# A change to a kernel

A Trainium2 kernel in raw Bass. Each change is traced through the code before it is run; then its result is given, and at the end why.

## The inputs

From the reference program:

~~~python
D_MODEL = 1024
BATCH = 1
SEQ = 256
DEPTH = 1
FOX_HEADS = 8
FOX_HEAD_DIM = 128
FOX_WIDTH = FOX_HEADS * FOX_HEAD_DIM
FOX_BLOCK = 128
GDN_HEADS = 8
GDN_HEAD_K = 128
GDN_HEAD_V = 128
GDN_K_WIDTH = GDN_HEADS * GDN_HEAD_K
GDN_V_WIDTH = GDN_HEADS * GDN_HEAD_V
GDN_CONV = 4
GDN_CONV_CH = 2 * GDN_K_WIDTH + GDN_V_WIDTH
GDN_CHUNK = 64
D_FF = 2816
FFN_CONV = 3
EPS = 1e-6
IN_SIZES = (FOX_WIDTH, FOX_WIDTH, FOX_WIDTH, FOX_HEADS,
            GDN_K_WIDTH, GDN_K_WIDTH, GDN_V_WIDTH, GDN_HEADS, GDN_HEADS, GDN_V_WIDTH,
            D_MODEL, D_MODEL)
D_IN = sum(IN_SIZES)
DEPTH_2 = 4
N_MIXERS = 3
D_FF_2 = 4 * D_MODEL
RMS_EPS = 1e-6
Q_BLOCK = 128
N_BUCKETS = 32
MAX_DISTANCE = 128
N_BIAS_HEADS = 16
A_HEADS = 16
A_HEAD_DIM = 64
IDX_HEADS = 8
IDX_DIM = 64
TOPK_MAX = 256
A_IN = A_HEADS * A_HEAD_DIM + 2 * A_HEAD_DIM + IDX_HEADS * IDX_DIM + IDX_DIM + IDX_HEADS
B_HEADS = 16
B_KV_HEADS = 4
B_HEAD_DIM = 64
WINDOW = 128
C_HEADS = 16
C_Q_RANK = 256
C_KV_RANK = 128
def setup_inputs(seed=0):
    out = dict(first_inputs(seed))
    for name, value in second_inputs(seed + 1).items():
        if name != "x":
            out[name + "_2"] = value
    return out
def setup_inputs(seed=0):
    import zlib
    import numpy as np
    out = dict(_drawn_inputs(seed))
    spreads = {}
    factors = {'a_q_gain_2': 8.0,
     'a_k_gain_2': 8.0,
     'b_q_gain_2': 8.0,
     'b_k_gain_2': 8.0,
     'c_q_a_gain_2': 8.0,
     'c_kv_a_gain_2': 7.903,
     'c_q_gain_2': 8.0,
     'c_k_gain_2': 8.0}
    for name, (base, spread) in spreads.items():
        noise = np.random.default_rng([zlib.crc32(name.encode()), seed]).standard_normal(out[name].shape)
        drawn = base * np.exp(spread * noise) if base else spread * noise
        out[name] = __import__('jax').numpy.asarray(drawn.astype(out[name].dtype))
    for name, factor in factors.items():
        out[name] = (out[name] * factor).astype(out[name].dtype)
    return out
~~~

## The kernel

This version passes the check below. Parts that the changes do not touch are left out, as marked.

~~~python
from contextlib import ExitStack
import numpy as np
import concourse.bass as bass
from concourse import mybir
P = 128
F32 = mybir.dt.float32
F32R = mybir.dt.float32r
I32 = mybir.dt.int32
ALU = mybir.AluOpType
ACT = mybir.ActivationFunctionType
AX = mybir.AxisListType.X
S = 256
# ... lines 13 to 16 left out
RAW, SPL = 8, 4
CHUNK = 1024
# ... lines 19 to 24 left out
AH = 16
# ... lines 26 to 44 left out
def build(nc, x, norm_mix, w_in, fox_f_bias, gdn_conv_w, gdn_a_log, gdn_dt_bias, gdn_norm,
# ... lines 46 to 52 left out
    with ctx:
# ... lines 54 to 64 left out
        raw = sb("raw", [P, RAW, CHUNK])
        wh = sb("wh", [P, SPL, CHUNK], F32R)
        wl = sb("wl", [P, SPL, CHUNK], F32R)
# ... lines 68 to 203 left out
        layer_blocks = []
        for layer in range(layers):
            kind, n = layer % 3, layer // 3
            b = {}
            if kind == 0:
# ... lines 209 to 215 left out
            elif kind == 1:
# ... lines 217 to 227 left out
            layer_blocks.append(b)
            it_ffn.append(add_ffn(layer + 1))
        arrive, total = [], [0] * RAW
        for c, ch in enumerate(chunks):
            total[c % RAW] += 16 * len(ch.pieces)
            arrive.append(total[c % RAW])
        def gid(it):
            return items[it][3]
        def raw_in(c):
            return sem(f"raw_in_{c % RAW}")
        def raw_view(c, w=None):
            ch = chunks[c]
            return raw[:, c % RAW, 0:ch.nk * ch.w].rearrange("p (k n) -> p k n", k=ch.nk)
        def size(c):
            return chunks[c].nk * chunks[c].w
        high_done = sem("high_done")
        split_done = sem("split_done")
# ... lines 245 to 261 left out
        for layer in range(layers):
# ... lines 263 to 266 left out
        for layer in range(layers):
# ... lines 268 to 336 left out
        PAIRS = AH // 2
# ... lines 338 to 426 left out
        def ready(engine, n, half=1):
# ... lines 428 to 437 left out
            else:
                layer = t_ffn.index(n)
                evacuated(engine, (blk_wo if layer == 0 else layer_blocks[layer - 1]["out"])[half])
# ... lines 441 to 443 left out
        def item_chunks(it):
            kind, c0 = items[it][0:2]
            return range(c0, c0 + (len(items[it][2]) if kind == "block" else 4))
        def accumulated(engine, it):
            kind, c0 = items[it][0:2]
            engine.wait_ge(spl_free, c0 + (len(items[it][2]) if kind == "block" else 8 * items[it][3]))
# ... lines 450 to 552 left out
        def gates_end_dve(dve, V, link):
            e = ge[:, :, 0:16]
            link(V.scalar_tensor_tensor(e, gu[:, :, 0:16], 1.0, e, ALU.subtract, ALU.subtract))
# ... lines 556 to 558 left out
            link(V.tensor_tensor(e, gl, e, ALU.subtract))
            V.scalar_tensor_tensor(lf, gx[:, :, 0:8], 0.0, ge[:, :, 0:8], ALU.min, ALU.subtract)
# ... lines 561 to 575 left out
        def delta_rule_dve(dve, V, link, conv_tap):
# ... lines 577 to 585 left out
            def first_inverse(g):
                upto(dve, "bt_done", g + 1)
                V.tensor_tensor(unit(TT)[:, 4 * g:4 * g + 4, :], eye,
                                (up if g < 2 else tpb)(g % 2).rearrange("p (u s) -> p u s", s=P), ALU.subtract)
                V.tensor_tensor(unit(TI)[:, 4 * g:4 * g + 4, :], eye,
                                first_b(g).rearrange("p (u s) -> p u s", s=P), ALU.subtract)                 .then_inc(sem("t_upd"), 1)
# ... lines 592 to 620 left out
            for level in range(1, 7):
                for g in range(4):
                    upto(dve, "ix_done", 4 * (level - 1) + g + 1)
                    upto(dve, "t_upd", 4 * level - 3 + g)
                    last = V.tensor_tensor(group(TT, g), group(TT, g), acc(2 * (g % 2)), ALU.subtract)
                    if level < 6:
                        last = V.tensor_tensor(group(TI, g), group(TI, g), acc(2 * (g % 2) + 1), ALU.subtract)
# ... lines 628 to 659 left out
            last.then_inc(sem("qn_done"), 1)
        def short_dve(dve, V, link, b, ahead, rests, layer):
            kind, lb = layer % 3, layer // 3
            nk = 1 if kind == 0 else 4
            kv = slot(2, 256 if kind == 0 else 1024).rearrange("p (t n) -> p t n", t=NT)
            kiw = slot(2, 144, 256).rearrange("p (t n) -> p t n", t=NT)
            dup = slot(1, nk * 256, 1024).rearrange("p (t g d e) -> p t g d e", t=NT, g=nk, d=2) if kind == 0 else \
                slot(1, 1024).rearrange("p (t g d e) -> p t g d e", t=NT, g=nk, d=2)
            q0, q1 = b["q"]
            out0 = b["out"][0]
            kk = kv[:, :, 0:64 * nk].rearrange("p t (g e) -> p t g e", e=64)
            gk = g_ak + lb if kind == 0 else g_bk
            def key_sums():
                evacuated(dve, b["kv"])
                ksq = slot(1, 128, 1536) if kind == 0 else slot(1, 512, 1024)
                ksq = ksq.rearrange("p (t g e) -> p t g e", t=NT, g=nk)
                link(V.tensor_tensor(ksq, kk, kk, ALU.mult))
                link(V.tensor_reduce(hss[:, 32:32 + 2 * nk], ksq.rearrange("p t g e -> p (t g) e"), AX, ALU.add))
                nh = 32 + 2 * nk
                V.tensor_scalar(hss[:, 32:nh], hss[:, 32:nh], 1.0 / 64, EPS, ALU.mult, ALU.add)\
                 .then_inc(sem("hn_in"), 1)
            def key_copies():
                upto(dve, "hn_done", 3 * SI[layer] + 1)
                for t in range(NT):
                    for g in range(nk):
                        n = 32 + t * nk + g
                        last = V.tensor_scalar(dup[:, t, g, :, :],
                                               kk[:, t, g, :].unsqueeze(1).broadcast_to([P, 2, 64]),
                                               hss[:, n:n + 1], None, ALU.mult)
                last.then_inc(sem("prep_done"), 1)
            def index_sum(h):
                upto(dve, "ir_done", 8 * lb + h + 1)
                if h > 0:
                    upto(dve, "ia_done", 8 * lb + h)
                for t in range(NT):
                    cols = slice(0, P) if t == 0 else slice(P, 3 * P)
                    w = widx[:, 8 * t + h:8 * t + h + 1]
                    if h == 0:
                        last = V.tensor_scalar(SC[:, cols], LG[:, 0, cols], w, None, ALU.mult)
                    else:
                        last = V.scalar_tensor_tensor(SC[:, cols], LG[:, h % 2, cols], w, SC[:, cols],
                                                      ALU.mult, ALU.add)
                last.then_inc(sem("ia_done"), 1)
            def take_eight():
                for t in range(NT):
                    cols = slice(0, P) if t == 0 else slice(P, 3 * P)
                    last = V.max(max8[:, 8 * t:8 * t + 8], SC[:, cols])
                link(last)
                for t in range(NT):
                    cols = slice(0, P) if t == 0 else slice(P, 3 * P)
                    last = V.match_replace(SC[:, cols], max8[:, 8 * t:8 * t + 8], SC[:, cols], TAKEN)
                link(last)
            if kind == 0:
                ahead(b["kiw"])
                rests(b["kv"], 0, 1)
                rests(q0, 0, 2)
                evacuated(dve, b["kiw"])
                kid = slot(1, 256, 1280).rearrange("p (t d e) -> p t d e", t=NT, d=2)
                for t in range(NT):
                    V.tensor_copy(kid[:, t], kiw[:, t, 0:64].unsqueeze(1).broadcast_to([P, 2, 64]))
                V.tensor_scalar(widx.rearrange("p (t h) -> p t h", t=NT), kiw[:, :, 64:72], 8 ** -0.5, None,
                                ALU.mult).then_inc(sem("kid_done"), 1)
                rests(q0, 2, 3)
                upto(dve, "kit_ps", 2 * lb + 2)
                upto(dve, "bias_copied", lb + 1)
                V.tensor_copy(slot(3, S, S), acc(2, S)).then_inc(sem("kc_ps"), 1)
                key_sums()
                rests(q0, 3, 4)
                index_sum(0)
                index_sum(1)
                key_copies()
                rests(q1, 0, 1)
                index_sum(2)
                index_sum(3)
                rests(q1, 1, 2)
                index_sum(4)
                index_sum(5)
                rests(q1, 2, 3)
                index_sum(6)
                index_sum(7)
# ... lines 740 to 757 stand in the diff
                link(V.tensor_scalar(AM, SC, -2.0e38, NEG, ALU.is_gt, ALU.mult))
                V.tensor_tensor(AM, AM, cmask[:, :], ALU.add).then_inc(sem("am_ready"), 1)
            else:
                ahead(q0)
                key_sums()
                rests(q1, 0, 1)
                key_copies()
                rests(q1, 1, 2)
                upto(dve, "kt_ps", SI[layer] + 1)
                V.tensor_scalar(slot(3, 1024), TP[:, :], gains[:, gk:gk + 1], None, ALU.mult).then_inc(sem("kc_ps"), 1)
                rests(q1, 2, 4)
                half_sums_dve(dve, V, link, q0, 0)
                rests(out0, 0, 2)
                half_norm_dve(dve, V, layer, 0)
                rests(out0, 2, 3)
        def latent_dve(dve, V, link, b, ahead):
            ahead(b["lat"] + 1)
            evacuated(dve, b["lat"])
            csv = cs.rearrange("p (c t i) -> p c t i", c=2, t=NT)
            sin, cos = csv[:, 0], csv[:, 1]
            upto(dve, "cs_done", 1)
            kr = slot(6, 64).rearrange("p (t n) -> p t n", t=NT)
            k1 = slot(6, 128, 64).rearrange("p (a t i) -> p a t i", a=4, t=NT)
            krsq = slot(6, 64, 256).rearrange("p (t n) -> p t n", t=NT)
            krs = slot(6, 2, 384)
            V.tensor_tensor(krsq, LAT[:, :, 384:416], LAT[:, :, 384:416], ALU.mult)
            link(V.tensor_tensor(kr, LAT[:, :, 384:416], rc_ck[:, 64:96].unsqueeze(1).broadcast_to([P, NT, 32]),
                                 ALU.mult))
            V.tensor_reduce(krs, krsq, AX, ALU.add)
            V.tensor_tensor(k1[:, 0], kr[:, :, 0:16], cos, ALU.mult)
            V.tensor_tensor(k1[:, 1], kr[:, :, 16:32], sin, ALU.mult)
            V.tensor_tensor(k1[:, 2], kr[:, :, 16:32], cos, ALU.mult)
            link(V.tensor_tensor(k1[:, 3], kr[:, :, 0:16], sin, ALU.mult))
            V.tensor_tensor(ropek[:, :, 0:16], k1[:, 0], k1[:, 1], ALU.subtract)
            V.tensor_tensor(ropek[:, :, 16:32], k1[:, 2], k1[:, 3], ALU.add)
            upto(dve, "lh_done", 1)
            for k in range(3):
                gain = g_cq + k if k < 2 else g_ckv
                last = V.scalar_tensor_tensor(uTl[:, k, :], TP[:, k * S:(k + 1) * S], gains[:, gain:gain + 1],
                                              uTh[:, k, :].bitcast(F32), ALU.mult, ALU.subtract)
            last.then_inc(sem("ll_done"), 1)
            for it in b["q"] + b["kv"]:
                ahead(it + 1)
            for it in b["q"]:
                evacuated(dve, it)
            wide = lambda v: v.rearrange("p (n e) -> p n e", e=QK3)
            link(V.tensor_reduce(hss[:, 0:32], wide(W3), AX, ALU.add))
            V.tensor_scalar(hss[:, 0:32], hss[:, 0:32], 1.0 / QK3, EPS, ALU.mult, ALU.add).then_inc(sem("h3_in"), 1)
            for it in b["kv"]:
                evacuated(dve, it)
            knope = A[:, 7 * SLOT:9 * SLOT].rearrange("p (n e) -> p n e", e=P)[:, :, 0:64]
            link(V.tensor_reduce(hss[:, 32:64], KSQ, AX, ALU.add))
            for t in range(NT):
                last = V.tensor_scalar(hss[:, 32 + 16 * t:48 + 16 * t], hss[:, 32 + 16 * t:48 + 16 * t],
                                       krs[:, t:t + 1], None, ALU.add)
            link(last)
            V.tensor_scalar(hss[:, 32:64], hss[:, 32:64], 1.0 / QK3, EPS, ALU.mult, ALU.add).then_inc(sem("h3_in"), 1)
            upto(dve, "h3_done", 1)
            link(V.tensor_tensor(wide(Q3), wide(Q3), hss[:, 0:32].unsqueeze(2).broadcast_to([P, 32, QK3]), ALU.mult))
            link(V.tensor_tensor(wide(Q3)[:, :, 64:96], wide(Q3)[:, :, 64:96],
                                 rc_cq[:, 64:96].unsqueeze(1).broadcast_to([P, 32, 32]), ALU.mult))
            rot = slot(4).rearrange("p (a n i) -> p a n i", a=4, i=16)
            for t in range(NT):
                for a, (lo, f) in enumerate(((64, cos), (80, sin), (80, cos), (64, sin))):
                    last = V.tensor_tensor(rot[:, a, 16 * t:16 * t + 16, :], Q3v[:, t, :, lo:lo + 16],
                                           f[:, t, :].unsqueeze(1).broadcast_to([P, 16, 16]), ALU.mult)
            link(last)
            V.tensor_tensor(wide(Q3)[:, :, 64:80], rot[:, 0], rot[:, 1], ALU.subtract)
            V.tensor_tensor(wide(Q3)[:, :, 80:96], rot[:, 2], rot[:, 3], ALU.add).then_inc(sem("q3_ready"), 1)
            upto(dve, "h3_done", 2)
            upto(dve, "q3_done", 8)
            rk = hss[:, 32:64]
            V.tensor_tensor(wide(Q3)[:, :, 0:64], knope, rk.unsqueeze(2).broadcast_to([P, 32, 64]), ALU.mult)
            for t in range(NT):
                last = V.tensor_tensor(Q3v[:, t, :, 64:96], ropek[:, t, :].unsqueeze(1).broadcast_to([P, 16, 32]),
                                       rk[:, 16 * t:16 * t + 16].unsqueeze(2).broadcast_to([P, 16, 32]), ALU.mult)
            last.then_inc(sem("q3_ready"), 1)
        def gate_sums_pe(pe, M):
            upto(pe, "g_done", 1)
            upto(pe, "gains_done", 2)
# ... lines 838 to 969 left out
        def short_pe(pe, M, transposes, b, block_mm, layer):
            kind, lb = layer % 3, layer // 3
            q0, q1 = b["q"]
            if kind == 0:
# ... lines 974 to 1008 left out
                block_mm(q1, within=inside_q1)
                query_transposes_pe(pe, transposes, layer, 0)
                upto(pe, "kc_ps", KC[layer] + 2)
            else:
# ... lines 1013 to 1025 left out
                block_mm(q1, within=inside_q1)
# ... lines 1027 to 1050 left out
        def _(sp):
# ... lines 1052 to 1056 left out
            def load(c, j=None, it=0):
                if c >= RAW:
                    sp.wait_ge(split_done, c - RAW + 1 + (8 * it if j is not None else 0))
# ... lines 1060 to 1062 left out
            def ffn_load(c, f, up_, k, it):
                sp.wait_ge(split_done, it * 8 + (c - RAW + 1))
# ... lines 1065 to 1115 left out
        def _(act):
# ... lines 1117 to 1122 left out
            def high(c, it=None):
                if it is None:
                    act.wait_ge(raw_in(c), arrive[c])
                    if c >= SPL:
                        act.wait_ge(spl_free, c - SPL + 1)
                else:
                    act.wait_ge(raw_in(c), it * per_iteration(arrive, c) + arrive[c])
                    act.wait_ge(spl_free, it * 8 + (c - SPL + 1))
                A_(wh[:, c % SPL, 0:size(c)], raw[:, c % RAW, 0:size(c)], ACT.Copy).then_inc(high_done, 1)
            def ahead(it):
                if it < len(items):
                    cs_ = list(item_chunks(it))
# ... lines 1135 to 1145 left out
            def highs(it, lo, hi):
                for c in list(item_chunks(it))[lo:hi]:
# ... lines 1148 to 1211 left out
            def att_core(n, blocks, query_half):
                hb, pb = AH * n, PAIRS * n
                seg = LTS if att_list[n].get("sink") else LT
                for i in range(PAIRS + 3):
                    if i == HALF1_STEP[n % 3]:
                        query_half(1)
                    if i < PAIRS:
# ... lines 1219 to 1226 left out
                    if 2 <= i < PAIRS + 2:
# ... lines 1228 to 1235 left out
                    if n % 3 == 0 and PAIRS <= i < PAIRS + 2:
                        highs(blocks["out"][0], i - PAIRS + 2, i - PAIRS + 3)
# ... lines 1238 to 1416 left out
            for layer in range(layers):
                b, kind, lb = layer_blocks[layer], layer % 3, layer // 3
                if kind == 2:
                    latent_act(act, A_, link, b, read_block)
                else:
                    q0, q1 = b["q"]
                    gq = g_aq + lb if kind == 0 else g_bq
# ... lines 1424 to 1433 left out
                    if kind == 0:
# ... lines 1435 to 1456 left out
                        for h in range(8):
                            index_relu(h)
                            if h % 2:
                                highs(q1, h // 2, h // 2 + 1)
# ... lines 1461 to 1464 left out
                    else:
                        read_block(b["kv"], lambda t: slot(2, 1024)[:, t * COLS:(t + 1) * COLS], COLS, r_tok)
                        highs(q1, 0, 4)
# ... lines 1468 to 1472 left out
                att_core(layer, b, None if kind == 2 else query_half)
# ... lines 1474 to 1478 left out
        def _(pool):
# ... lines 1480 to 1521 left out
                pool.wait_ge(ss_done, q + 1)
                link(pool.tensor_scalar(r_sq, ss, 1.0 / D, EPS, ALU.mult, ALU.add))
                link(pool.tensor_tensor(r_sq, r_sq, mhalf[:, 0:NT], ALU.pow))
                pool.tensor_tensor(r_sq, r_sq, r_sq, ALU.mult).then_inc(r_done, 1)
            def rms_after_final(q):
                pool.wait_ge(ss_done, q + 1)
                link(pool.tensor_scalar(ss, ss, 1.0 / D, EPS, ALU.mult, ALU.add))
                link(pool.tensor_tensor(ss, ss, mhalf[:, 0:NT], ALU.pow))
                pool.tensor_tensor(r_tok, r_tok, ss, ALU.mult).then_inc(r_done, 1)
            rms(0)
            pool.wait_ge(sem("rel_built"), 1)
            pool.dma_start(bias_table, stage_bt).then_inc(sem("bias_out"), 16)
            for m in range(4):
                upto(pool, "nr_in", m + 1)
                part = nr[:, 8 * m:8 * m + 8]
                pool.tensor_tensor(part, part, mhalf[:, 0:8], ALU.pow).then_inc(sem("nr_done"), 1)
            idx = 0
            for level in range(7):
                for g in range(4):
                    if level == 0:
                        upto(pool, "aa_done", g + 1)
                    if idx >= 6:
                        upto(pool, "iu_done", idx - 5)
                    elif idx >= 4:
                        upto(pool, "t_upd", idx - 3)
                    pool.tensor_tensor((first_b(g) if level == 0 else Bm[:, g % 2, :]).rearrange("p (u s) -> p u s", s=P),
                                       unit(DA)[:, 4 * g:4 * g + 4, :],
                                       lvl[:, level, :].unsqueeze(1).broadcast_to([P, 4, P]),
                                       ALU.mult).then_inc(sem("b_done"), 1)
                    idx += 1
                if 1 <= level < 5:
                    g = level - 1
                    upto(pool, "at_done", g + 1)
                    v = unit(DT)[:, 4 * g:4 * g + 4, :]
                    pool.tensor_tensor(v, v, tri[:, :].unsqueeze(1).broadcast_to([P, 4, P]), ALU.mult)\
                        .then_inc(sem("am_done"), 1)
            for j in range(2):
                evacuated(pool, blk_gz[j])
            pool.tensor_tensor(GATE, GATE, rc_gdn.unsqueeze(1).broadcast_to([P, 16, P]), ALU.mult)\
                .then_inc(sem("gz_done"), 1)
            upto(pool, "oss_done", 1)
            link(pool.tensor_scalar(oss, oss, 1.0 / P, EPS, ALU.mult, ALU.add))
            pool.tensor_tensor(oss, oss, mhalf[:, 0:16], ALU.pow).then_inc(sem("ro_done"), 1)
            pool.wait_ge(t_ready, 1)
            for h in range(H1):
                if h >= 4:
                    pool.wait_ge(s_done, h - 3)
                for t in range(NT):
                    last = pool.tensor_scalar(LF[:, h % 4, t, :], sgt[:, :], lf[:, t, h:h + 1], None, ALU.mult)
                last.then_inc(lf_done, 1)
            def load_bias(n):
                skew = bass.AP(bias_table.tensor, 0, [[1, P], [3 * P, AH], [1, S]])
                pool.dma_start(A[:, 3 * SLOT:5 * SLOT].rearrange("p (h s) -> p h s", s=S), skew)\
                    .then_inc(sem("bias_in"), 16)
            pool.dma_start(Xv, x[0].rearrange("(t p) d -> p t d", p=P)).then_inc(sem("x_again"), 16)
            pool.wait_ge(t_split, 4 * t_y + 4)
            pool.wait_ge(sem("bias_out"), 16)
            load_bias(0)
            pool.dma_start(slot(2, D), norm_final.partition_broadcast(P)).then_inc(sem("nf_in"), 16)
            rms(1)
            rms(2)
            bm = 0
            for layer in range(layers):
                kind = layer % 3
                if layer == 0:
                    rms_after_final(rms_index(t_mix[0]))
                else:
                    rms(rms_index(t_mix[layer]))
                if kind == 2:
                    upto(pool, "ls_done", 1)
                    pool.tensor_scalar(lat_ss[:, 0:2], lat_ss[:, 0:2], 1.0 / 256, EPS, ALU.mult, ALU.add)
                    link(pool.tensor_scalar(lat_ss[:, 2:4], lat_ss[:, 2:4], 1.0 / 128, EPS, ALU.mult, ALU.add))
                    pool.tensor_tensor(lat_ss, lat_ss, mhalf[:, 0:4], ALU.pow).then_inc(sem("lr_done"), 1)
                    for n in range(2):
                        upto(pool, "h3_in", n + 1)
                        pool.tensor_tensor(hss[:, 32 * n:32 * n + 32], hss[:, 32 * n:32 * n + 32], mhalf[:, 0:32],
                                           ALU.pow).then_inc(sem("h3_done"), 1)
                else:
                    nh = 34 if kind == 0 else 40
                    def norm_power(n, lo, hi):
# ... lines 1602 to 1611 stand in the diff
                        upto(pool, "bias_copied", 1)
                        upto(pool, "kc_ps", KC[layer] + 1)
                    mask = AM if kind == 0 else wmask[:, :]
                    for h in range(AH):
                        if kind == 1 and h == 4:
                            norm_power(2, 16, 32)
                        if h >= 4:
                            pool.wait_ge(max_done, hb + h - 3)
                        if kind == 1:
                            if h >= 6:
                                pool.wait_ge(tr_done, hb + h - 5)
                            for c in (P, 3 * P + 1):
                                pool.tensor_copy(lg_t[:, h % 6, c:c + 1], nsink[:, h:h + 1])
                        pool.tensor_tensor(BM[:, h % 4, 0:P], BIAS[:, h, P:S], mask[:, 0:P], ALU.add)
                        pool.tensor_tensor(BM[:, h % 4, P:3 * P], BIAS[:, h, :], mask[:, P:3 * P], ALU.add)\
                            .then_inc(bm_done, 1)
                if layer == 2:
                    pool.wait_ge(ov_done, 3 * PAIRS)
                    load_bias(1)
                rms_squared(rms_index(t_ffn[layer + 1]))
        @block.vector
        def _(dve):
            V = dve
            chain = [0]
            def link(ins):
                chain[0] += 1
                ins.then_inc(sem("dve_chain"), 1)
                dve.wait_ge(sem("dve_chain"), chain[0])
            def rest(c, it=None):
                dve.wait_ge(high_done, c + 1 if it is None else it * 8 + (c + 1))
                n = size(c)
                V.tensor_tensor(wl[:, c % SPL, 0:n], raw[:, c % RAW, 0:n], wh[:, c % SPL, 0:n].bitcast(F32),
                                ALU.subtract).then_inc(split_done, 1)
            def rests(it, lo, hi):
                for c in list(item_chunks(it))[lo:hi]:
                    rest(c)
            def ahead(it, between=None):
                if it < len(items):
                    cs_ = list(item_chunks(it))
                    for i, c in enumerate(cs_):
                        rest(c)
                        if i == 0 and it in stage_of and stage_of[it] in t_mix:
                            f = items[it - 1]
                            dve.wait_ge(spl_free, f[1] + 8 * f[3] - 2)
                            add_to_x(t_ready, 0, f[2])
                        if i == min(1, len(cs_) - 1) and it in stage_of and stage_of[it] not in whole:
                            low_half(stage_of[it], 0)
                        if i == len(cs_) - 2 and between is not None:
                            between()
                        if i == 0 and it - 1 in stage_of and items[it - 1][0] == "block":
                            low_half(stage_of[it - 1], 1)
                            if it - 1 == after_final:
                                final_norm()
            def final_norm():
                dve.wait_ge(r_done, 3)
                upto(dve, "nf_in", 16)
                for half in range(2):
                    cols = slice(half * COLS, (half + 1) * COLS)
                    for t in range(NT):
                        last = V.scalar_tensor_tensor(X[:, t, cols], X[:, t, cols], r_tok[:, t:t + 1],
                                                      slot(2, D)[:, cols], ALU.mult, ALU.mult)
                last.then_inc(sem("xn_done"), 1)
            def low_half(n, half):
                gain = T_STAGES[n][1]
                for quarter in range(2):
                    k0 = 4 * half + 2 * quarter
                    dve.wait_ge(t_high, 4 * n + 2 * half + quarter + 1)
                    if gain is None:
                        last = V.tensor_tensor(hTl[:, k0:k0 + 2, :], tpb(quarter).rearrange("p (k s) -> p k s", s=S),
                                               hTh[:, k0:k0 + 2, :].bitcast(F32), ALU.subtract)
                    else:
                        for k in range(2):
                            last = V.scalar_tensor_tensor(hTl[:, k0 + k, :], tpb(quarter, S, k * S),
                                                          gains[:, gain + k0 + k:gain + k0 + k + 1],
                                                          hTh[:, k0 + k, :].bitcast(F32), ALU.mult, ALU.subtract)
                    last.then_inc(t_split, 1)
            def normalise_pair(h):
                link(V.reciprocal(esum_v[:, :, h:h + 2], esum_v[:, :, h:h + 2]))
                for t in range(NT):
                    both = lg_t[:, h % 6:h % 6 + 2, LT[t]]
                    last = V.tensor_tensor(both, both, esum_v[:, t, h:h + 2].unsqueeze(2).broadcast_to([P, 2, (t + 1) * P]),
                                           ALU.mult)
                return last
            def fox_core():
                for i in range(H1 // 2 + 3):
                    if i < H1 // 2:
                        for h in (2 * i, 2 * i + 1):
                            dve.wait_ge(s_done, h + 1)
                            if h >= 6:
                                dve.wait_ge(pt_done, h - 5)
                            for t in range(NT):
                                k = t * AH + h
                                last = V.tensor_tensor_reduce(
                                    lg_t[:, h % 6, LT[t]], score_bank(h)[:, MT[t]], cmask[:, MT[t]],
                                    -1.0, 3.0e38, ALU.add, ALU.min, mx[:, k:k + 1])
                            last.then_inc(m_done, 1)
                    if 1 <= i <= H1 // 2:
                        h = 2 * i - 2
                        dve.wait_ge(p_done, h + 2)
                        normalise_pair(h).then_inc(pn_done, 1)
                    if i >= 3:
                        for h in (2 * i - 6, 2 * i - 5):
                            dve.wait_ge(fh_done, h + 1)
                            V.tensor_tensor(hTl[:, h, :], acc(h % 2, S), hTh[:, h, :].bitcast(F32),
                                            ALU.subtract).then_inc(o_done, 1)
            def att_core(n, blocks):
                c = att_list[n]
                hb, pb = AH * n, PAIRS * n
                bm0 = (0, AH, None, 2 * AH)[n]
                def output_low(p):
                    dve.wait_ge(oh_done, pb + p + 1)
                    V.tensor_tensor(hTl[:, p, :], acc(p % 2, S), hTh[:, p, :].bitcast(F32),
                                    ALU.subtract).then_inc(ol_done, 1)
                for i in range(PAIRS + 4):
                    if n % 3 == 1 and i == 1:
                        half_sums_dve(dve, V, link, blocks["q"][1], 1)
                    if i == HALF1_NORM[n % 3]:
                        half_norm_dve(dve, V, n, 1)
                    if n % 3 == 1 and i == 3:
                        rests(blocks["out"][0], 3, 4)
                    if i < PAIRS:
                        dve.wait_ge(qk_done, pb + i + 1)
                        for h in (2 * i, 2 * i + 1):
                            mask = cmask[:, :] if bm0 is None else BM[:, h % 4, :]
                            if bm0 is not None:
                                dve.wait_ge(bm_done, bm0 + h + 1)
                            if h >= 6:
                                dve.wait_ge(tr_done, hb + h - 5)
                            start = nsink[:, h:h + 1] if c.get("sink") else 3.0e38
                            for t in range(NT):
                                k = t * AH + h
                                last = V.tensor_tensor_reduce(
                                    lg_t[:, h % 6, LT[t]], score_bank(h)[:, MT[t]], mask[:, MT[t]],
                                    -c["scale"], start, ALU.add, ALU.min, mx[:, k:k + 1])
                            last.then_inc(max_done, 1)
                    if 4 <= i < PAIRS:
                        output_low(i - 4)
                    if 1 <= i <= PAIRS:
                        h = 2 * i - 2
                        dve.wait_ge(exp_done, hb + h + 2)
# ... lines 1752 to 1757 stand in the diff
                n, b = it_n[f], it_base[f]
                c0 = items[it][1]
                cv = slot(0, 1024).rearrange("p (k s) -> p k s", s=S)
                fc = fconvw[:, :, :]
                def conv(j, static):
                    def w(tap, k):
                        tile = (k // 2) * 22 + k % 2
                        if static is None:
                            return fc[:, tap, bass.ds(j * 2 + tile, 1)]
                        return fc[:, tap, 2 * static + tile:2 * static + tile + 1]
                    dve.wait_ge(ut_done, j + (b + 1))
                    for tap in (2, 1, 0):
                        d = 2 - tap
                        for k in range(4):
                            src = TP[:, k * S:(k + 1) * S - d]
                            if tap == 2:
                                last = V.tensor_scalar(cv[:, k, :], src, w(tap, k), None, ALU.mult)
                            else:
                                last = V.scalar_tensor_tensor(cv[:, k, d:S], src, w(tap, k), cv[:, k, d:S],
                                                              ALU.mult, ALU.add)
                        last.then_inc(conv_step, 1)
                        dve.wait_ge(conv_step, j * 3 + (3 * b + 3 - tap))
                def body(j, nxt, begin=False):
                    if nxt:
                        for k in range(4):
                            rest(c0 + 4 + k, j)
                            if begin and k == 0:
                                low_half(stage_of[it], 1)
                    conv(j, None if nxt else n - 1)
                    if not nxt:
                        rest(c0 + 8 * (n - 1) + 4)
                    dve.wait_ge(gate_done, j + (b + 1))
                    V.tensor_tensor(slot(1, 512), slot(0, 512), slot(0, 512, 512), ALU.mult).then_inc(prod_done, 1)
                    dve.wait_ge(prod_done, j + (b + 1))
                    dve.wait_ge(uh_done, j + (b + 1))
                    V.tensor_tensor(uTl[:, 0:2, :], slot(1, 512).rearrange("p (k s) -> p k s", s=S),
                                    uTh[:, 0:2, :].bitcast(F32), ALU.subtract).then_inc(ul_done, 1)
                    for k in range(4):
                        if nxt:
                            rest(c0 + 8 + k, j)
                        elif k:
                            rest(c0 + 8 * (n - 1) + 4 + k)
                body(0, True, True)
                with dve.Fori(1, n - 1) as j:
                    body(j, True)
                body(n - 1, False)
            def ffn_squared(f, it):
                n, b, ub = it_n[f], it_base[f], u_base[f]
                c0 = items[it][1]
                def relu_squared(j, src):
                    dve.wait_ge(relu_done, j + (b - it_n[0] + 1))
                    V.tensor_tensor(hid[:, :], src, hid[:, :], ALU.mult).then_inc(hid_done, 1)
                def sum_relu_squared(j):
                    dve.wait_ge(relu_done, j + (b - it_n[0] + 1))
                    for bank_pair, cols in ((UP, slice(0, COLS)), (TP, slice(COLS, 2 * COLS))):
                        v = hid[:, cols].rearrange("p (m s) -> p m s", s=S)
                        last = V.tensor_tensor(v, bank_pair[:, :].rearrange("p (m s) -> p m s", s=COLS)[:, :, 0:S],
                                               v, ALU.add)
                    last.then_inc(sum_done, 1)
                    dve.wait_ge(sum_done, j + (b - it_n[0] - 2 * f + 1))
                    V.scalar_tensor_tensor(hid[:, :], hid[:, :], 0.0, hid[:, :], ALU.max, ALU.mult)\
                        .then_inc(hid_done, 1)
                def u_low(j, half):
                    dve.wait_ge(uh_done, j * 2 + (ub + half + 1))
                    V.tensor_tensor(uTl[:, 2 * half:2 * half + 2, :],
                                    hid[:, half * COLS:(half + 1) * COLS].rearrange("p (k s) -> p k s", s=S),
                                    uTh[:, 2 * half:2 * half + 2, :].bitcast(F32), ALU.subtract).then_inc(ul_done, 1)
                rest(c0 + 4)
                low_half(stage_of[it], 1)
                rest(c0 + 5)
                rest(c0 + 6)
                relu_squared(0, AC[:, 2 * COLS:4 * COLS])
                rest(c0 + 7)
                u_low(0, 0)
                u_low(0, 1)
                for k in range(4):
                    rest(c0 + 8 + k)
                relu_squared(1, UP[:, :])
                for half in range(2):
                    rest(c0 + 12 + 2 * half)
# ... lines 1838 to 1867 left out
            def residual_blocks(blocks, last_signal=None):
# ... lines 1869 to 1875 left out
                for j, it in enumerate(blocks):
# ... lines 1877 to 1961 left out
            link(V.tensor_scalar(tmpn, tmpn, 12582912.0, None, ALU.subtract))
# ... lines 1963 to 2014 left out
            for n, (blocks, gate, gated) in enumerate(((blk_bf, G_FOX, blk_gf), (blk_bg, G_GDN, blk_gg))):
                for j, it in enumerate(blocks):
# ... lines 2017 to 2036 left out
            for layer in range(layers):
                b, kind = layer_blocks[layer], layer % 3
                if kind == 2:
# ... lines 2040 to 2052 left out
        def _(pe):
# ... lines 2054 to 2056 left out
            def use(c, it, outs, lh, ll, k0, first, last):
                pe.wait_ge(split_done, c + 1 if it is None else it * 8 + (c + 1 - 8))
                ch = chunks[c]
                w_hi = wh[:, c % SPL, 0:size(c)].rearrange("p (k n) -> p k n", k=ch.nk)
                w_lo = wl[:, c % SPL, 0:size(c)].rearrange("p (k n) -> p k n", k=ch.nk)
# ... lines 2062 to 2077 left out
            def use_across(c, it, outs, k0):
                pe.wait_ge(split_done, c + 1 if it is None else it * 8 + (c + 1 - 8))
                w_hi = wh[:, c % SPL, :].rearrange("p (k n) -> p k n", n=COLS)
                w_lo = wl[:, c % SPL, :].rearrange("p (k n) -> p k n", n=COLS)
# ... lines 2082 to 2093 left out
            def use_wide(c, it, k0):
                pe.wait_ge(split_done, it * 8 + (c + 1 - 8))
                w_hi = wh[:, c % SPL, :].rearrange("p (k n) -> p k n", n=COLS)
                w_lo = wl[:, c % SPL, :].rearrange("p (k n) -> p k n", n=COLS)
# ... lines 2098 to 2145 left out
            def fox_core(blocks_of):
                for i in range(H1 // 2 + 3):
                    if i in (1, 3):
                        for blocks in blocks_of:
                            evacuated(pe, blocks[1 - i // 2])
# ... lines 2151 to 2181 left out
            def att_core(n):
                c = att_list[n]
                hb, pb = AH * n, PAIRS * n
                for i in range(PAIRS + 3):
                    if i == 1 and n % 3 < 2:
                        evacuated(pe, layer_blocks[n]["q"][1])
                    if i < PAIRS:
# ... lines 2189 to 2195 left out
                    if i == HALF1_STEP[n % 3]:
                        evacuated(pe, layer_blocks[n]["q"][0])
                        query_transposes_pe(pe, transposes, n, 1)
                    if 2 <= i < PAIRS + 2:
# ... lines 2200 to 2347 left out
            for layer in range(layers):
                b, kind = layer_blocks[layer], layer % 3
                if kind == 2:
# ... lines 2351 to 2354 left out
                if gid(b["out"][0]) % 2:
                    pe.wait_ge(ol_done, PAIRS * (layer + 1))
# ... lines 2357 to 2366 left out
def kernel(**inputs):
# ... lines 2368 to 2371 left out
    for name in _INS:
        a = np.ascontiguousarray(inputs[name])
        arrays[f"in_{name}"] = a
        args[name] = nc.dram_tensor(f"in_{name}", a.shape, mybir.dt.from_np(a.dtype), kind="ExternalInput").ap()
    args["out"] = nc.dram_tensor("out_0", (1, S, D), F32, kind="ExternalOutput").ap()
# ... lines 2377 to 2379 left out
~~~

## The check

Each version is built for the chip and then run in the instruction-level simulator with its race detector on. The run must end, and the outputs must be finite and agree with the reference within bounds. A version can fail by a data race, a semaphore race, a deadlock, NaN or inf, wrong values, a read of memory that it has not written, or a refusal by the build. The simulator fills memory that was never written with NaN and refuses most reads of bytes that still belong to an earlier tile. The race detector takes semaphore waits and drains, with what follows from them, as order. Queue order serves between TensorE's matmuls and transposes, except in the row-tile case below; on another engine it does not order a compute instruction's write after an earlier compute instruction's read, whatever the distance. It also counts as data races, when nothing orders them, two engines on one PSUM bank and 32-partition quadrant, reads included; two matmuls from different row tiles of one tiling mode into one bank and quadrant; and two Pool instructions in which different Q7 cores both read or both write the same 16 partitions, the cores being counted from each operand's start partition. A wait on an engine's compute instruction covers its earlier compute instructions. Most reads of SBUF or PSUM bytes last written under another tensor's name are refused, padding included.

## Change 1, to the kernel above

~~~diff
--- before.py
+++ after.py
@@ -740,18 +740,15 @@
                 upto(dve, "ia_done", 8 * lb + 8)
                 link(V.tensor_tensor(SC, SC, cmask[:, :], ALU.add))
                 take_eight()
-                rests(q1, 3, 4)
                 take_eight()
                 upto(dve, "kt_ps", SI[layer] + 1)
                 V.tensor_scalar(slot(3, S), acc(2, S), gains[:, gk:gk + 1], None, ALU.mult).then_inc(sem("kc_ps"), 1)
                 take_eight()
                 half_sums_dve(dve, V, link, q0, 0)
                 take_eight()
-                rests(out0, 0, 1)
                 take_eight()
                 half_norm_dve(dve, V, layer, 0)
                 take_eight()
-                rests(out0, 1, 2)
                 take_eight()
                 half_sums_dve(dve, V, link, q1, 1)
                 take_eight()
@@ -1602,10 +1599,21 @@
                         upto(pool, "hn_in", 3 * SI[layer] + n + 1)
                         pool.tensor_tensor(hss[:, lo:hi], hss[:, lo:hi], mhalf[:, 0:hi - lo], ALU.pow)\
                             .then_inc(sem("hn_done"), 1)
+                    def pool_rest(c):
+                        pool.wait_ge(high_done, c + 1)
+                        pool.wait_ge(split_done, c)
+                        pool.tensor_tensor(wl[:, c % SPL, 0:size(c)], raw[:, c % RAW, 0:size(c)],
+                                           wh[:, c % SPL, 0:size(c)].bitcast(F32), ALU.subtract)\
+                            .then_inc(split_done, 1)
+                    q1_last = item_chunks(b["q"][1])[3]
                     norm_power(0, 32, nh)
+                    if kind == 0:
+                        pool_rest(q1_last)
                     norm_power(1, 0, 16)
                     hb = AH * layer
                     if kind == 0:
+                        pool_rest(q1_last + 1)
+                        pool_rest(q1_last + 2)
                         norm_power(2, 16, 32)
                         upto(pool, "am_ready", layer // 3 + 1)
                     else:
@@ -1752,6 +1760,8 @@
                         normalise_pair(h).then_inc(norm_done, 1)
                     if i >= PAIRS:
                         output_low(i - 4)
+                    if n % 3 == 0 and i == PAIRS + 1:
+                        dve.wait_ge(split_done, item_chunks(blocks["out"][0])[2])
                     if n % 3 == 0 and PAIRS + 1 <= i < PAIRS + 3:
                         rests(blocks["out"][0], i - PAIRS + 1, i - PAIRS + 2)
             def ffn(f, it):
~~~

### Trace

1. The diff, hunk by hunk.
- `short_dve`, kind 0: three DVE blocks are removed, `rests(q1, 3, 4)`, `rests(out0, 0, 1)` and `rests(out0, 1, 2)`. They touch `wl`, `wh`, `raw`, `high_done` and `split_done`.
- Pool, per layer of kind 0 or 1: `pool_rest(c)` and `q1_last = item_chunks(b["q"][1])[3]` are added. `pool_rest(q1_last)` follows `norm_power(0, 32, nh)` for kind 0.
- Pool, kind 0: `pool_rest(q1_last + 1)` and `pool_rest(q1_last + 2)` are added before `norm_power(2, 16, 32)`.
- `att_core` on DVE, `n % 3 == 0`, `i == PAIRS + 1`: a wait on `split_done` is added, for the value `item_chunks(blocks["out"][0])[2]`.

2. Counting of the intended hand-over. Let q be the first chunk of q1 in one kind 0 layer. DVE splits q, q+1 and q+2 in `rests(q1, 0, 1)`, `(1, 2)` and `(2, 3)`, so `split_done` stands at q+3. The removed calls were q+3, then out0 chunks 0 and 1. PE waits `split_done >= c + 1`, a count in chunk order, which takes out0 to begin at q+4. So `q1_last` should be q+3, with q+4 and q+5 after it. Pool waits `split_done >= q+3`, then increments to q+4, q+5 and q+6. DVE's new wait is for the value q+6, and it then runs `rests(out0, 2, 3)` and, at `i = PAIRS + 2`, `rests(out0, 3, 4)`. Each change of incrementing engine has a wait between the two. As a count, this hand-over closes.

3. Does a Pool write of `wl[:, c % SPL]` meet PE still reading chunk c-4? ACT's `high` runs `act.wait_ge(spl_free, c - SPL + 1)` before writing `wh` and incrementing `high_done`. Pool waits `high_done >= c + 1`, so the PE release is inherited. SP's reload of `raw` waits `split_done, c - RAW + 1`, and ACT's next write of that `wh` slot waits on `spl_free`. PE releases chunk c only after `split_done >= c + 1`. The WAR hazards close provided that c is the right chunk.

4. Is the operand form legal on Pool? All three operands lie in SBUF, 128 partitions from partition 0, and the Trainium skill bars GpSimd from PSUM. The subtraction keeps the DVE form, F32 inputs and the F32R tensor `wl` as output. The core-split rule is not touched, since every operand starts at partition 0. Whether the builder objects to an F32R output from Pool is not stated by any printed line.

5. Which chunk is c? `q1_last = item_chunks(b["q"][1])[3]` reads `b`. In the DVE, ACT and PE layer loops the name is set each trip, for instance `b, kind = layer_blocks[layer], layer % 3` and `b, kind, lb = layer_blocks[layer], layer % 3, layer // 3`. The Pool loop reads `for layer in range(layers):` followed by `kind = layer % 3`. The `if layer == 0` / `else` with `rms_after_final` and `rms`, the kind 2 branch, `nh = 34 if kind == 0 else 40` and `def norm_power(n, lo, hi)` come next. None of these binds `b`, and the loop is printed from its header to the added lines.

6. Where does `b` come from, then? Pool's body is nested in `build`, where `for layer in range(layers):` runs `b = {}` and `layer_blocks.append(b)`. After that loop the name keeps the last dictionary. `bm0 = (0, AH, None, 2 * AH)[n]` and `DEPTH_2 = 4` give four layers with kinds 0, 1, 2, 0, so the last dictionary is layer 3's. It has a `"q"` of two blocks, so no Python error arises. Lines 263 to 336 and 1480 to 1521 are partly left out and could rebind the name, but a binding made before the Pool loop is still one value for all trips. It cannot name both layer 0's and layer 3's q1.

7. Layer 0 by hand with `b = layer_blocks[3]`. Let q0L be layer 0's first q1 chunk and Z be layer 3's fourth q1 chunk, which lies far beyond it: the FFN of layer 0, layers 1 and 2 and their FFNs come between. DVE's `key_sums` raises `hn_in` to 1, and Pool's `norm_power(0, 32, 34)` raises `hn_done` to 1. Pool then issues `pool.wait_ge(high_done, Z + 1)`.

8. Can `high_done` reach Z + 1 first? ACT's `high(c)` needs `spl_free >= c - SPL + 1`, so it can lead PE by four chunks at most. PE's `use` of chunk q0L+3 waits `split_done >= q0L + 4`. DVE leaves the count at q0L+3 after `rests(q1, 2, 3)`, and its own call for q0L+3 is gone. Only Pool could supply the increment, and Pool stands at the wait for Z + 1. PE stops, `spl_free` stops, and ACT stops at most a few chunks later.

9. Does DVE have another way on? After the index sums it runs `take_eight`, `half_sums_dve(..., q0, 0)` and then `half_norm_dve(dve, V, layer, 0)`. That norm needs the power that Pool makes in `norm_power(1, 0, 16)`, which is behind the blocked `pool_rest`. The body of `half_norm_dve` is left out. Even past it, `half_sums_dve(..., q1, 1)` works on q1, which PE cannot finish. The next DVE increment of `split_done` is in `att_core` behind `split_done >= q0L + 6`, which is also unreachable.

10. Cycle: Pool waits on ACT (`high_done`), ACT on PE (`spl_free`), PE on `split_done` for q0L+3, which only Pool could raise. If a left-out line bound `b` to layer 0 instead, layer 0 would pass. In layer 3, `pool_rest` would then find old counts satisfied and raise `split_done` for the wrong chunks, which is a fault as well.

11. Remaining places. With the three DVE calls gone, are DVE's own operations still ordered? `take_eight` ends in `link(last)` after its `match_replace` pair, so two calls in a row are ordered by `dve_chain`. The lost `high_done` wait before the second `take_eight` guarded nothing there: `index_sum(7)` already waited on `ir_done`. In kind 1 the name `q1_last` is computed but not used.

12. Weighing. The slots and counts close for the intended chunk. The stale `b` makes Pool wait at layer 0 for a chunk of layer 3, and nothing can move the four engines past it. Before that wait Pool has made no extra increment and no write to `wl`, so no race or wrong value comes first. The stop is certain on every schedule if `b` is the last dictionary. The forecast is a deadlock in layer 0.

Verdict before the run: it deadlocks (chance of passing: 4 in 100).

### Result

The version deadlocked.

~~~text
DeadlockException: Deadlock detected!
simulate(): machine quiescent with 63 timeline(s) still parked — deadlock:
  core 0 I-1836: parked on SemWait { wait: SyncWait { sync_type: semaphore, id: 102, ant_name: Some("s_spl_free"), wait_mode: sem_ge_imm, wait_value: Some(199), wait_reg: None }, receive_overhead_ns: 8 }
  core 0 I-3614: parked on SemWait { wait: SyncWait { sync_type: semaphore, id: 100, ant_name: Some("s_high_done"), wait_mode: sem_ge_imm, wait_value: Some(452), wait_reg: None }, receive_overhead_ns: 8 }
[cut]
~~~

## Trying a fix

Steps 5 to 8 found this fault. `s_high_done` at 452 fits Pool's `pool.wait_ge(high_done, c + 1)` with c = 451, step 7's Z; `s_spl_free` at 199 is likely a q1 wait. The message is cut. The lookup must use `layer_blocks[layer]`, as the other engines' loops do.

~~~diff
--- before.py
+++ after.py
@@ -1606,5 +1606,5 @@
                                            wh[:, c % SPL, 0:size(c)].bitcast(F32), ALU.subtract)\
                             .then_inc(split_done, 1)
-                    q1_last = item_chunks(b["q"][1])[3]
+                    q1_last = item_chunks(layer_blocks[layer]["q"][1])[3]
                     norm_power(0, 32, nh)
                     if kind == 0:
~~~

Pool now takes q+3, q+4 and q+5 of its own layer, and `split_done` passes from DVE at q+3 to Pool and back at q+6, with a wait at each hand-over. `norm_power(1, 0, 16)` still precedes the out0 chunks. The remaining risk is an order that a removed `high_done` wait gave DVE, or a left-out `highs` position that blocks Pool. The build already accepted Pool's F32R output, so a pass is likely. Chance of passing: 82 in 100.

The patched version passed the check.

The pass bears out that the stale `b` was the fault. The patch cures it: each trip now names its own layer's chunks, all three splits stay on Pool, no wait is added, and nothing is given up. The run does not test the hand-over waits one by one, and the patched version was not run on a chip. The printed Pool loop shows no second use of `b`.

## Why change 1 failed

The deciding rule comes from the code: Python resolves `b` when the program is built, so a stale name fixes a wrong wait value. Before the change the DVE calls took q1 and out0 from `short_dve`'s own parameter `b`. A chip would hang too: the wait is in the program, and the Trainium skill's page on debugging hangs lists unsatisfiable semaphore waits as a cause.

The trace in hindsight. The forecast of a deadlock in layer 0 was right. Steps 5 and 6 decided it by finding no binding of `b` in Pool's loop, and steps 7, 8 and 10 gave the cycle. Step 6 rested on left-out lines for the absence of a rebinding, and step 9 on the left-out body of `half_norm_dve`; the message and the pass of the patched version settle the first. The patched version also bears out step 2's chunk order and settles step 4's doubt about an F32R output from Pool, as far as build and simulator go. The alternative in step 10, with `b` bound to layer 0, was not run.

To carry over. When work on a chunk moves to another engine's function, check that each name in the moved index that differs by layer holds the value of the current trip in that engine's own loop. A same-named variable left over from an earlier build loop can supply the last layer's chunk and turn the hand-over wait into a deadlock.
